# A change to a kernel

A Trainium2 kernel in raw Bass. Each change is traced through the code before it is run; then its result is given, and at the end why.

## The inputs

From the reference program:

~~~python
D_MODEL = 1024
BATCH = 1
SEQ = 128
DEPTH = 4
DEC_BATCH = 1
DEC_SEQ = 128
PAST_LEN = 128
GRID_W = 64
N_MIXERS = 3
N_POOL_LAYERS = (DEPTH + 2) // 3
N_ATTN_LAYERS = (DEPTH + 1) // 3
N_FOURIER_LAYERS = DEPTH // 3
POOL_WINDOWS = (2, 4, 8, 16)
POOL_GROUPS = 4
POOL_CH = D_MODEL // POOL_GROUPS
HEAD_DIM = 64
N_HEADS = D_MODEL // HEAD_DIM
WIN_ROWS = 8
WIN_COLS = 16
FOURIER_GROUPS = 4
N_EXPERTS = 16
N_EXPERT_GROUPS = 4
EXPERTS_PER_GROUP = N_EXPERTS // N_EXPERT_GROUPS
TOP_K = 2
D_EXPERT = 512
EPS = 1e-6
ATTN_SCALE = HEAD_DIM ** -0.5
kernel_name = 'hybrid_pool_natten_fourier_moe_dit_step'
_drawn_inputs = setup_inputs
def setup_inputs(seed: int = 0) -> dict:
    key = jax.random.key(seed)
    kk = jax.random.split(key, 24)
    D = D_MODEL
    def nrm(k, shape, s):
        return jax.random.normal(k, shape, jnp.float32) * s
    return {
        'x_prompt': nrm(kk[0], (BATCH, SEQ, D), 1.0),
        'x_sample': nrm(kk[1], (DEC_BATCH, DEC_SEQ, D), 1.0),
        'cache_k': nrm(kk[2], (DEC_BATCH, N_ATTN_LAYERS, PAST_LEN, N_HEADS, HEAD_DIM), 1.0),
        'cache_v': nrm(kk[3], (DEC_BATCH, N_ATTN_LAYERS, PAST_LEN, N_HEADS, HEAD_DIM), 1.0),
        'c': nrm(kk[4], (DEC_BATCH, D), 1.0),
        'c_ctx': nrm(kk[5], (D,), 1.0),
        'ada_w': nrm(kk[6], (DEPTH, D, 6 * D), 0.5 * D ** -0.5),
        'ada_b': nrm(kk[7], (DEPTH, 6 * D), 0.01),
        'norm1_g': 1.0 + nrm(kk[8], (DEPTH, D), 0.1),
        'norm2_g': 1.0 + nrm(kk[9], (DEPTH, D), 0.1),
        'pool_w': nrm(kk[10], (N_POOL_LAYERS, POOL_GROUPS, POOL_CH, POOL_CH), POOL_CH ** -0.5),
        'pool_scale': 1.0 + nrm(kk[11], (N_POOL_LAYERS, D), 0.1),
        'attn_wqkv': nrm(kk[12], (N_ATTN_LAYERS, D, 3 * D), D ** -0.5),
        'attn_wo': nrm(kk[13], (N_ATTN_LAYERS, D, D), D ** -0.5),
        'attn_rpb': nrm(kk[14], (N_ATTN_LAYERS, N_HEADS, 2 * WIN_ROWS - 1, 2 * WIN_COLS - 1), 0.1),
        'fourier_w': nrm(kk[15], (N_FOURIER_LAYERS, D, D), D ** -0.5),
        'router_w': nrm(kk[16], (D, N_EXPERTS), D ** -0.5),
        'router_b': nrm(kk[17], (N_EXPERTS,), 0.01),
        'moe_w_gate': nrm(kk[18], (DEPTH, N_EXPERTS, D, D_EXPERT), D ** -0.5),
        'moe_w_up': nrm(kk[19], (DEPTH, N_EXPERTS, D, D_EXPERT), D ** -0.5),
        'moe_w_down': nrm(kk[20], (DEPTH, N_EXPERTS, D_EXPERT, D), D_EXPERT ** -0.5),
        'final_norm_g': 1.0 + nrm(kk[21], (D,), 0.1),
    }
def setup_inputs(seed=0):
    import zlib
    import numpy as np
    out = dict(_drawn_inputs(seed))
    spreads = {}
    factors = {}
    for name, (base, spread) in spreads.items():
        noise = np.random.default_rng([zlib.crc32(name.encode()), seed]).standard_normal(out[name].shape)
        drawn = base * np.exp(spread * noise) if base else spread * noise
        out[name] = __import__('jax').numpy.asarray(drawn.astype(out[name].dtype))
    for name, factor in factors.items():
        out[name] = (out[name] * factor).astype(out[name].dtype)
    return out
~~~

## The kernel

This version passes the check below. Parts that the changes do not touch are left out, as marked.

~~~python
from contextlib import ExitStack
import numpy as np
import concourse.bass as bass
from concourse import mybir
F32 = mybir.dt.float32
F32R = mybir.dt.float32r
I32 = mybir.dt.int32
ALU = mybir.AluOpType
ACT = mybir.ActivationFunctionType
AX_X = mybir.AxisListType.X
P = 128
D = 1024
DB = D // P
SEQ = 128
NSEQ = 2
T = NSEQ * SEQ
DEPTH = 4
HEADS = 16
HD = 64
PAIRS = HEADS // 2
E = 16
GROUP = 4
NG = E // GROUP
# ... lines 24 to 33 left out
HALF = D // 2
RING = 12
UNIT = 2048
THIRDS = 3
# ... lines 38 to 51 left out
GROUP_UNITS = [
    (kind, e, h)
    for block, e in (("gu", 0), ("gu", 1), ("dn", 0), ("gu", 2), ("dn", 1), ("gu", 3), ("dn", 2), ("dn", 3))
    for kind, h in ([("gate", 0), ("up", 0), ("gate", 1), ("up", 1)] if block == "gu" else [("dn", 0), ("dn", 1)])
]
# ... lines 57 to 62 stand in the diff
    FIRST_OF_LAYER.append(_n)
    for _u in BEFORE_EXPERTS[_l]:
        UNIT_AT[_u] = _n
# ... lines 66 to 73 stand in the diff
SQUARES = [2, 8, 3, 4, 3, 4, 3, 8, 3]
SQUARES_BY = [sum(SQUARES[:n + 1]) for n in range(2 * DEPTH + 1)]
# ... lines 76 to 78 left out
C_IDENT, C_TRI, C_ONES, C_IOTA, C_SEL = 0, 128, 256, 384, 512
C_LIMITS, C_BEFORE, C_THRESH, C_PARTS, C_END = 1024, 1027, 1043, 1083, 1099
VALS = NSEQ * NG + NSEQ
def host_constants():
    i = np.arange(P)
    base = np.zeros((P, C_END), np.float32)
# ... lines 85 to 114 left out
    four[:, P:2 * P] = -np.sin(wn) / np.sqrt(SEQ)
    c = np.arange(256)
    wc = 2 * np.pi * np.outer(c, c) / 256
# ... lines 118 to 125 stand in the diff
          pool_scale, attn_wqkv, attn_wo, attn_rpb, fourier_w, router_w, router_b, moe_w_gate, moe_w_up,
          moe_w_down, final_norm_g, k_base, k_pool, k_attn, k_four,
          y_prompt, y_sample, new_cache_k, new_cache_v):
    ctx = ExitStack()
    with ctx:
        def sb(name, shape, dt=F32, stack=ctx):
            return stack.enter_context(nc.sbuf_tensor(name, shape, dt))
        def sem(name):
            return ctx.enter_context(nc.semaphore(name))
        x = sb("x", [P, NSEQ, D])
        ring = sb("ring", [P, RING, UNIT])
# ... lines 137 to 145 left out
        y = gb[:, 0, :].rearrange("p (s d) -> p s d", s=NSEQ)
        g2x = sb("g2x", [P, NSEQ, HALF])
# ... lines 148 to 154 stand in the diff
        rt = sb("rt", [P, NSEQ])
        rs = sb("rs", [P, NSEQ])
        newton = sb("newton", [P, NSEQ])
        posx = sb("posx", [P, MAX_ROUNDS * NG + 1, NSEQ, GROUP])
        gx = sb("gx", [P, NG, NSEQ, GROUP])
# ... lines 160 to 168 stand in the diff
        r_den = sb("r_den", [P, NSEQ])
# ... lines 170 to 175 stand in the diff
        iota = const[:, C_IOTA:C_IOTA + SLOTS]
        limits = const[:, C_LIMITS:C_LIMITS + 3]
        before = const[:, C_BEFORE:C_BEFORE + 16]
# ... lines 179 to 181 left out
        with ExitStack() as moe:
            hT = sb("hT", [P, DB, T], F32, moe)
            xh = sb("xh", [P, NSEQ, D], F32, moe)
            h_hi = sb("h_hi", [P, NSEQ, D], F32R, moe)
# ... lines 186 to 192 stand in the diff
        with ExitStack() as moe2:
            sb("moe2_hT", [P, DB, T], F32, moe2)
            y_hi = sb("y_hi", [P, NSEQ, HALF], F32R, moe2)
            y_lo = sb("y_lo", [P, NSEQ, HALF], F32R, moe2)
        with ExitStack() as at:
            sb("at_hT", [P, DB, T], F32, at)
            soft = sb("soft", [P, 2, 2, 3 * P], F32, at)
            pT = sb("pT", [P, 2, 2, 3 * P], F32, at)
            qT = sb("qT", [P, DB, T], F32, at)
            kT = sb("kT", [P, DB, T], F32, at)
# ... lines 203 to 212 stand in the diff
        with ExitStack() as pl:
# ... lines 214 to 234 stand in the diff
        s_x_in = sem("s_x_in")
        s_rw_in = sem("s_rw_in")
        s_zero = sem("s_zero")
        s_vt = sem("s_vt")
# ... lines 239 to 244 stand in the diff
        s_psr = sem("s_psr")
        s_rows = sem("s_rows")
        s_adat = sem("s_adat")
        s_mod = sem("s_mod")
        s_grow = sem("s_grow")
# ... lines 250 to 254 left out
        s_ms = sem("s_ms")
# ... lines 256 to 266 left out
        s_kc = sem("s_kc")
# ... lines 268 to 294 left out
        s_lg = sem("s_lg")
        s_sig = sem("s_sig")
        s_tok = sem("s_tok")
        s_thi = sem("s_thi")
        s_tlo = sem("s_tlo")
        s_mask = sem("s_mask")
        s_pos = sem("s_pos")
# ... lines 302 to 311 stand in the diff
        s_xg = sem("s_xg")
        s_oht = sem("s_oht")
        s_ohs = sem("s_ohs")
        s_guc = sem("s_guc")
# ... lines 316 to 332 left out
        def bank_before(i):
            return max((k for k in range(i) if JOB_BANK[k] == JOB_BANK[i]), default=None)
# ... lines 335 to 358 stand in the diff
                for v, (kind, e, h) in enumerate(GROUP_UNITS):
# ... lines 360 to 372 stand in the diff
                with sp.If(n > 1):
                    with sp.Fori(NG, n * NG) as k:
                        group(l, base, k)
                base = sp.snap(base + n * NG)
            for s in range(NSEQ):
                for r in range(2):
                    sp.wait_ge(s_yo, 2 * s + r + 1)
                    cols = slice(r * HALF, (r + 1) * HALF)
                    sp.dma_start((y_prompt, y_sample)[s][0][:, cols], x[:, s, cols]).then_inc(s_out, 16)
            sp.wait_ge(s_out, 64)
        @block.gpsimd
        def _(pool):
            def ada_bias(t):
# ... lines 386 to 388 left out
                for j in range(4):
                    at = cc * UNIT + j * 512
                    pool.dma_start(adabr[32 * j:32 * j + NSEQ, t % 2, :],
# ... lines 392 to 402 stand in the diff
            ada_bias(0)
            ada_bias(1)
# ... lines 405 to 420 left out
            for r in range(2):
                for kr in range(2):
                    src = bass.AP(tensor=bias_dram.tensor, offset=(kr - r + 1) * P,
                                  ap=[[1, GRID_W], [3 * P, HEADS], [1, GRID_W]])
                    pool.dma_start(braw[r * GRID_W:(r + 1) * GRID_W, :, kr * GRID_W:(kr + 1) * GRID_W], src).then_inc(s_bias, 16)
# ... lines 426 to 430 left out
            for t in range(8, 10):
                ada_bias(t)
# ... lines 433 to 438 stand in the diff
            pool.wait_ge(s_ms, 6)
            pool.dma_start(kpool[:, :, :].rearrange("p g t -> p (g t)"), k_pool).then_inc(s_kc, 16)
            pool.wait_ge(s_pos, DEPTH)
            pool.dma_start(gain[:, :], final_norm_g.partition_broadcast(P)).then_inc(s_kc, 16)
        @block.scalar
        def _(ac):
# ... lines 445 to 451 left out
            ac.wait_ge(s_zero, 4)
# ... lines 453 to 456 left out
            def square(src, s, i, at, wide):
                nc.scalar.activation(xh[:, s, at:at + wide], src, ACT.Square, accum_out=ssq[:, s, i:i + 1]).then_inc(s_sq, 1)
            def normed_rows(n, src):
# ... lines 460 to 464 left out
                for r in range(2):
                    nc.scalar.activation(xh[:, 0, r * HALF:(r + 1) * HALF], src[r], ACT.Copy, scale=rs[:, 0:1]).then_inc(s_xha, 1)
# ... lines 467 to 477 left out
            def modulated(l, which, n):
                ac.wait_ge(s_mod, 3 * l + (1 if which == 0 else 3))
                for j in (0, 2):
                    ac.wait_ge(s_hp, 4 * TURNED_BEFORE[n] + j + 1)
                    for b in (2 * j, 2 * j + 1):
                        for s in range(NSEQ):
                            at = (b % 2) * T + s * SEQ
                            ins = nc.scalar.activation(hT[:, b, s * SEQ:(s + 1) * SEQ], ps[:, HT_BANKS[n % 2][j], at:at + SEQ],
# ... lines 486 to 570 left out
            def token_sums(l):
                ac.wait_ge(s_mod, 3 * l + 1)
                for b in range(0, DB, 2):
                    ac.wait_ge(s_f1, b + 1)
                    for s in range(NSEQ):
                        ins = nc.scalar.activation(fsum[:, :, b, s * SEQ:(s + 1) * SEQ],
                                                   ps[:, b % 3, s * T:(s + 1) * T].rearrange("p (i n) -> p i n", i=2),
                                                   ACT.Copy, scale=amul[:, l, 0, b, s:s + 1])
                    ins.then_inc(s_f1a, 1)
            def fourier(l):
                for g in range(4):
                    ac.wait_ge(s_f2, g + 1)
                    nc.scalar.activation(fT[:, 2 * g:2 * g + 2, :], ps[:, SPECTRUM_BANKS[g], :].rearrange("p (d t) -> p d t", d=2),
                                         ACT.Copy).then_inc(s_f2a, 1)
                gate_rows(l)
                projected(l)
            def router(l):
# ... lines 588 to 590 left out
                def high(i):
                    ac.wait_ge(s_tok, 4 * l + i + 1)
                    m = (i % 2) * 64
                    nc.scalar.activation(h_hi[:, i // 2, :].rearrange("p (b m) -> p b m", b=DB)[:, :, m:m + 64],
                                         ps[:, TOKEN_BANKS[i], :].rearrange("p (m b) -> p b m", b=DB), ACT.Copy).then_inc(s_thi, 1)
                high(0)
                ac.wait_ge(s_lg, l + 1)
# ... lines 598 to 600 left out
                    high(i)
                nc.scalar.preload_act_table(ACT.Silu)
# ... lines 603 to 608 stand in the diff
                                         ps[:, (B_G, B_T)[j % 2], :], ACT.Copy).then_inc(s_xg, 1)
                def copy_gate_up(e):
                    ac.wait_ge(s_used, used(EXPERTS_AT[l] + AT_IN_GROUP[("up", e, 1)], l, it))
                    nc.scalar.activation(gu[:, :, :], ps[:, B_GU, :].rearrange("p (m j) -> p j m", j=FB),
                                         ACT.Copy).then_inc(s_guc, 1)
# ... lines 614 to 617 left out
                def high_y(e):
                    if e > 0 or not first:
                        ac.wait_ge(s_cmb, it4 + e)
                    for s in range(NSEQ):
# ... lines 622 to 631 stand in the diff
                    high_y(e - 1)
                    silu(e)
                copy_gate_up(GROUP - 1)
# ... lines 635 to 675 left out
        def _(v):
            links = [0]
            def link(ins):
                links[0] += 1
                ins.then_inc(s_link, 1)
                v.wait_ge(s_link, links[0])
# ... lines 682 to 687 stand in the diff
                v.wait_ge(s_sq, SQUARES_BY[n])
                if PIECES[n] == 1:
                    link(v.tensor_copy(ss[:, :], ssq[:, :, 0]))
                else:
                    link(v.tensor_reduce(ss[:, :], ssq[:, :, 0:PIECES[n]], AX_X, ALU.add))
                v.tensor_scalar(ms[:, :], ss[:, :], 1.0 / D, EPS, ALU.mult, ALU.add).then_inc(s_ms, 1)
# ... lines 694 to 697 left out
                v.scalar_tensor_tensor(rs[:, :], newton[:, :], 1.5, rs[:, :], ALU.add, ALU.mult).then_inc(s_rs, 1)
# ... lines 699 to 701 left out
            def normed_rows():
                for r in range(2):
                    v.tensor_scalar(xh[:, 1, r * HALF:(r + 1) * HALF], X_ROWS[r], rs[:, 1:2], None, ALU.mult).then_inc(s_xhd, 1)
# ... lines 705 to 711 left out
            def modulated(l, which, n):
                v.wait_ge(s_mod, 3 * l + (1 if which == 0 else 3))
                for j in (1, 3):
                    v.wait_ge(s_hp, 4 * TURNED_BEFORE[n] + j + 1)
                    for b in (2 * j, 2 * j + 1):
                        for s in range(NSEQ):
                            at = (b % 2) * T + s * SEQ
                            ins = v.tensor_scalar(hT[:, b, s * SEQ:(s + 1) * SEQ], ps[:, HT_BANKS[n % 2][j], at:at + SEQ],
                                                  amul[:, l, which, b, s:s + 1], mods[:, l, 3 * which * DB + b, s:s + 1],
                                                  ALU.mult, ALU.add)
                    ins.then_inc(s_hd, 1)
            def ada_rows(t, l, base):
                v.wait_ge(s_used, used(UNIT_AT[("ada", t, ADA_UNITS - 1)], l, base))
                v.wait_ge(s_adab[t % 2], 64 * (t // 2 + 1))
                v.tensor_tensor(rows[:, :], ps[:, B_ADA, :], adabr[:, t % 2, :], ALU.add).then_inc(s_rows, 1)
                of, cc = t // THIRDS, t % THIRDS
                if cc > 0:
                    v.wait_ge(s_rows, t + 1)
# ... lines 730 to 736 stand in the diff
                of, cc = t // THIRDS, t % THIRDS
                v.wait_ge(s_adat, t + 1)
                ins = v.tensor_copy(mods[:, of, cc * 16:(cc + 1) * 16, :].rearrange("p (j m) s -> p j m s", j=4),
                                    ps[:, B_ADA, :].rearrange("p (m j r) -> p j m r", m=4, j=4)[:, :, :, 0:NSEQ])
                if cc == 1:
                    ins.then_inc(s_mod, 1)
                else:
                    link(ins)
                    which = cc // 2
                    gain = vecs[:, 16 + which * 32 + of * DB:16 + which * 32 + (of + 1) * DB]
                    v.scalar_tensor_tensor(amul[:, of, which, :, :], mods[:, of, (1 + 3 * which) * DB:(2 + 3 * which) * DB, :], 1.0,
                                           gain.unsqueeze(2).to_broadcast([P, DB, NSEQ]), ALU.add, ALU.mult).then_inc(s_mod, 1)
            def add_piece(bank_piece, gate, piece):
                link(v.tensor_tensor(gate, bank_piece, gate, ALU.mult))
                v.tensor_tensor(piece, piece, gate, ALU.add).then_inc(s_xr, 1)
            def mixer_pool(l):
                j = l // 3
                v.wait_ge(s_z, 3 * j + 2)
                v.tensor_copy(ztok[:, 1, :, :].rearrange("p s n -> p (s n)"), ps[:, B_ACC + 1, :]).then_inc(s_zd, 1)
                v.wait_ge(s_used, used(UNIT_AT[("pool", j, 0)], l, bases[l]))
                v.tensor_copy(ztok[:, 3, :, :].rearrange("p s n -> p (s n)"), ps[:, B_ACC + 3, :]).then_inc(s_zd, 1)
            def pool_added(l):
                j = l // 3
                v.wait_ge(s_gb, 4 * (l + 1))
                for g in range(4):
                    v.wait_ge(s_pm, 4 * j + g + 1)
                    cols = slice(g * 256, (g + 1) * 256)
                    add_piece(ps[:, B_ACC + g, :].rearrange("p (s n) -> p s n", s=NSEQ), gb[:, :, cols],
                              x[:, :, cols])
            def projected(l, name, done_before, banks):
                for cc in range(2):
                    cols = slice(cc * HALF, (cc + 1) * HALF)
# ... lines 769 to 774 left out
            def attention(l):
# ... lines 776 to 792 left out
                def normalise(hp):
# ... lines 794 to 796 left out
                    for half, (a, b) in enumerate(((0, P), (P, 3 * P))):
                        r = mstat[:, par, 0, half:4:2].unsqueeze(2).to_broadcast([P, 2, b - a])
                        ins = v.tensor_tensor(soft[:, par, :, a:b], soft[:, par, :, a:b], r, ALU.mult)
# ... lines 800 to 846 left out
            def token_sums(l):
                v.wait_ge(s_mod, 3 * l + 1)
                for b in range(1, DB, 2):
                    v.wait_ge(s_f1, b + 1)
                    for s in range(NSEQ):
                        ins = v.tensor_scalar(fsum[:, :, b, s * SEQ:(s + 1) * SEQ],
# ... lines 853 to 855 left out
                    if b % 4 == 3:
                        v.wait_ge(s_f1a, (b + 1) // 2)
                        v.wait_ge(s_f1d, (b + 1) // 2)
                        first = fsum[:, 0, b - 3:b + 1, :].rearrange("p b (s n) -> p b s n", s=NSEQ)[:, :, :, 0]
# ... lines 860 to 871 left out
            def router(l):
# ... lines 873 to 880 left out
                at = 0
                for i in range(3):
                    m = 3 - i
                    ins = v.tensor_tensor(r_pair[:, :, at:at + m], sel[:, :, i:i + 1].to_broadcast([P, NSEQ * NG, m]),
# ... lines 885 to 899 left out
                v.tensor_tensor(mask.rearrange("p s (g e) -> p (s g) e", e=GROUP), r_top[:, 0:NSEQ * NG, :],
                                best.unsqueeze(2).to_broadcast([P, NSEQ * NG, GROUP]), ALU.mult).then_inc(s_mask, 1)
# ... lines 902 to 913 left out
            def after_first_places(l):
                mask, sc, pm = r_mask[:, :, :], r_sc[:, :, :], r_pm[:, :, :, :]
                link(v.tensor_tensor(r_w[:, :, :], sc, mask, ALU.mult))
                link(v.tensor_reduce(r_den[:, :], r_w[:, :, :], AX_X, ALU.add))
                link(v.reciprocal(r_den[:, :], r_den[:, :]))
# ... lines 919 to 925 stand in the diff
                    v.tensor_scalar(posx[:, r * NG:(r + 1) * NG, :, :], pm.rearrange("p s g e -> p g s e"),
                                    -1.0 - SLOTS * r, None, ALU.add)
# ... lines 928 to 930 left out
                v.tensor_scalar(rounds[:, l:l + 1], r_cnt[:, 4:5], 1.0, None, ALU.add).then_inc(s_rounds, 1)
                v.wait_ge(s_rounds, l + 1)
            bases = [0]
            for l in range(DEPTH):
# ... lines 935 to 977 left out
                def onehots(group, count):
# ... lines 979 to 982 left out
                    v.wait_ge(s_oh, count)
                def onehots_again(group):
                    pos = posx[:, :, :, :].rearrange("p k s e -> p (k s e)")[:, bass.ds(group * 8, 8)]
# ... lines 986 to 994 stand in the diff
                                        ps[:, B_T, :].rearrange("p (j c) -> p j c", c=P)[:, :, SLOTS:2 * SLOTS],
                                        ALU.mult).then_inc(s_prod, 1)
                    def output(e):
                        v.wait_ge(s_used, used(EXPERTS_AT[l] + AT_IN_GROUP[("dn", e, 1)], l, it))
                        v.wait_ge(s_y, it8 + (2 * GROUP + 2 * e))
                        for s in range(NSEQ):
                            v.scalar_tensor_tensor(y[:, s, :], ps[:, B_Y, :], gslot[:, e:e + 1], g2x[:, s, :],
                                                   ALU.mult, ALU.mult).then_inc(s_yf, 1)
                    def low_y(e):
                        if e > 0 or not first:
                            v.wait_ge(s_cmb, it4 + e)
# ... lines 1006 to 1016 stand in the diff
                        if e == GROUP - 2:
                            product(GROUP - 1)
# ... lines 1019 to 1021 left out
                v.wait_ge(s_posx, 1)
# ... lines 1023 to 1028 stand in the diff
                    ada_mods(3)
                v.wait_ge(s_g2x, 2 * (l + 1))
# ... lines 1031 to 1038 left out
            for s in range(NSEQ):
                for r in range(2):
                    cols = slice(r * HALF, (r + 1) * HALF)
                    src = ps[:, B_ACC + r, :] if s == 0 else x[:, s, cols]
                    v.scalar_tensor_tensor(x[:, s, cols], src, rs[:, s:s + 1], gain[:, cols],
                                           ALU.mult, ALU.mult).then_inc(s_yo, 1)
# ... lines 1045 to 1052 stand in the diff
                for i in range(a, b):
                    w = unit(UNIT_AT[("ada", t, i)], l, base)
# ... lines 1055 to 1057 left out
                    mm.then_inc(s_used, 1)
# ... lines 1059 to 1066 left out
            def normed(n):
                for j in range(4):
# ... lines 1069 to 1073 left out
                    for b in (2 * j, 2 * j + 1):
                        for s in range(NSEQ):
                            at = (b % 2) * T + s * SEQ
# ... lines 1077 to 1085 left out
            def first_gates(l, s):
# ... lines 1087 to 1089 left out
                for j in range(2):
                    at = C_SEL + (2 * s + j) * P
# ... lines 1092 to 1143 left out
            def attention(l, base):
                def room(i):
                    if i == 1:
                        sums_out(l)
                    k = bank_before(i)
                    if k is not None:
                        emptied(k)
# ... lines 1151 to 1162 left out
                def by_channel(i, w, n):
                    room(i)
                    for d in range(2):
                        for b in range(DB):
                            at = (b % 4) * 512 + (2 * n + d) * P
# ... lines 1168 to 1170 left out
                def by_token(i, w, s):
                    room(i)
                    for b in range(DB):
                        at = (b % 4) * 512
# ... lines 1175 to 1182 left out
                def scores(hp):
                    if hp >= 1:
                        pe.wait_ge(s_exp, 4 * hp)
                    for i, (q, keys) in enumerate(((qT[:, hp, 0:SEQ], kT[:, hp, 0:SEQ]), (qT[:, hp, SEQ:T], kT[:, hp, SEQ:T]),
                                                   (qT[:, hp, SEQ:T], ckT[:, hp, :]))):
                        for e in range(2):
                            part = slice(e * HD, (e + 1) * HD)
# ... lines 1190 to 1328 left out
            def router(l, base):
# ... lines 1330 to 1336 left out
                def by_token(i):
                    s, half = i // 2, i % 2
# ... lines 1339 to 1376 left out
            for l in range(DEPTH):
# ... lines 1378 to 1415 left out
                    ada_turn(10)
                router(l, base)
# ... lines 1418 to 1425 stand in the diff
                        for d in range(2):
                            b = 2 * j + d
                            n2 = 0
                            for h in (h_hi, h_lo):
                                for s in range(NSEQ):
                                    mm = pe.matmul(ps[:, (B_G, B_T)[j % 2], d * 256:(d + 1) * 256], h[:, s, b * P:(b + 1) * P],
                                                   onehot[:, s, :, 0:SLOTS], start=(n2 == 0), stop=(n2 == 3))
# ... lines 1433 to 1442 stand in the diff
                                pe.wait_ge(s_xg, it4 + (b // 2 + 1))
                            mg = pe.matmul(ps[0:SLOTS, B_GU, :], xg[:, b, e, :], wg[:, i * F:(i + 1) * F],
# ... lines 1445 to 1447 left out
                        mg.then_inc(s_used, 1)
                        mu.then_inc(s_used, 1)
# ... lines 1450 to 1474 stand in the diff
                            mm = pe.transpose(ps[:, B_T, j * P:(j + 1) * P], gu[:, j, :], ident)
                        mm.then_inc(s_turn, 1)
# ... lines 1477 to 1487 stand in the diff
                                    mm = pe.matmul(ps[r * SLOTS:(r + 1) * SLOTS, B_Y, :], act[:, j, :],
                                                   w[:, i * D + r * HALF:i * D + (r + 1) * HALF],
                                                   start=(j == 0), stop=(j == FB - 1))
                            mm.then_inc(s_used, 1)
                    def combine(e, it8, ago=0):
                        for s in range(NSEQ):
                            pe.wait_ge(s_y, it8 + (2 * GROUP * (1 - ago) + 2 * e + s + 1))
# ... lines 1495 to 1501 stand in the diff
                    gather(0)
                    gather(1)
# ... lines 1504 to 1562 left out
~~~

## The check

Each version is built for the chip and then run in the instruction-level simulator with its race detector on. The run must end, and the outputs must be finite and agree with the reference within bounds. A version can fail by a data race, a semaphore race, a deadlock, NaN or inf, wrong values, a read of memory that it has not written, or a refusal by the build. The simulator fills memory that was never written with NaN and refuses most reads of bytes that still belong to an earlier tile.

## Change 1, to the kernel above

~~~diff
--- before.py
+++ after.py
@@ -57,6 +57,9 @@
 NU = len(GROUP_UNITS)
 AT_IN_GROUP = {u: i for i, u in enumerate(GROUP_UNITS)}
 LAYER_UNITS = NG * NU
+SIDES = {0: "spare", 7: "rows", 9: "channels"}
+SIDE_UNITS = {GROUP_UNITS[i]: side for i, side in SIDES.items()}
+RING_UNITS = [i for i in range(NU) if i not in SIDES]
 UNIT_AT, EXPERTS_AT, FIRST_OF_LAYER = {}, [], []
 _n = 0
 for _l in range(DEPTH):
@@ -66,8 +69,23 @@
         _n += 1
     EXPERTS_AT.append(_n)
     _n += LAYER_UNITS
+def place(u, l):
+    v = u - EXPERTS_AT[l]
+    return u - len(SIDES) * l - sum(1 for i in SIDES if i < v)
+def place_later(u, l):
+    return u - len(SIDES) * (l + 1)
+USE_OF = {}
+for _l in range(DEPTH):
+    for _u in range(FIRST_OF_LAYER[_l], EXPERTS_AT[_l] + NU):
+        if _u - EXPERTS_AT[_l] not in SIDES:
+            USE_OF[place(_u, _l)] = _u
+    for _u in range(EXPERTS_AT[_l] + NU, EXPERTS_AT[_l] + LAYER_UNITS):
+        USE_OF[place_later(_u, _l)] = _u
 B_GU, B_T, B_Y, B_G, B_ACC = 0, 1, 2, 3, 4
 B_ADA = B_G
+TURNED_BANKS = [B_T, B_Y, B_G]
+GATES_W = 2 * GROUP
+TURNED_W = SEQ + GATES_W
 HT_BANKS = [[0, 1, 2, 0], [B_ACC, B_ACC + 1, B_ACC + 2, B_ACC + 3]]
 B_PART, B_LOG, TOKEN_BANKS = 0, B_Y, [B_ACC, B_ACC + 1, B_ACC + 2, B_T]
 GATE_BANKS = [[(0, 1, 2), (0, 1, 1)], [(0, 1, 6), (0, 1, 7)], [(0, 1, 2), (0, 1, 2)], [(0, 1, 2), (0, 1, 1)]]
@@ -118,8 +136,8 @@
     both = np.concatenate([np.cos(wc), np.sin(wc)], axis=1) / 16.0
     four[:, 2 * P:] = both.reshape(2, P, 512).transpose(1, 0, 2).reshape(P, 1024)
     return {"k_base": base, "k_pool": pool.reshape(P, 512), "k_attn": attn.reshape(P, 256), "k_four": four}
-def landed(u, l, base):
-    return base * 32 + (16 * (u // RING + 1) - 128 * l)
+def landed(at, l, base):
+    return base * 32 + (16 * (at // RING + 1) - 128 * l)
 def used(u, l, base):
     return base * NU + (u + 1 - LAYER_UNITS * l)
 def build(nc, x_prompt, x_sample, cache_k, cache_v, c, c_ctx, ada_w, ada_b, norm1_g, norm2_g, pool_w,
@@ -148,7 +166,6 @@
         grow = sb("grow", [P, 2, 512])
         rows = sb("rows", [P, 512])
         adabr = sb("adabr", [P, 2, 512])
-        psr = sb("psr", [P, 512])
         ssq = sb("ssq", [P, NSEQ, 4])
         ss = sb("ss", [P, NSEQ])
         ms = sb("ms", [P, NSEQ])
@@ -160,9 +177,10 @@
         rounds = sb("rounds", [P, DEPTH], I32)
         r_sc = sb("r_sc", [P, NSEQ, E])
         r_val = sb("r_val", [P, VALS, GROUP])
-        r_pair = sb("r_pair", [P, NSEQ * NG, 6])
         r_ge = sb("r_ge", [P, VALS, 16])
         r_by = sb("r_by", [P, 2, VALS, GROUP])
+        r_pair = r_by[:, :, :, :].rearrange("p i n e -> p (i n e)")[:, 0:NSEQ * NG * 6].rearrange("p (n i) -> p n i", i=6)
+        mstat = r_ge[:, 0:2, 0:12].rearrange("p a (i n) -> p a i n", i=3)
         r_top = sb("r_top", [P, VALS, GROUP])
         r_mask = sb("r_mask", [P, NSEQ, E])
         r_w = sb("r_w", [P, NSEQ, E])
@@ -170,6 +188,9 @@
         r_pm = sb("r_pm", [P, NSEQ, NG, GROUP])
         r_cnt = sb("r_cnt", [P, 8])
         gslot = sb("gslot", [P, GROUP])
+        spare = sb("spare", [P, UNIT])
+        gpair = sb("gpair", [P, GROUP, 2])
+        idg = sb("idg", [P, NSEQ, TURNED_W], F32R)
         ident = const[:, C_IDENT:C_IDENT + P]
         tri = const[:, C_TRI:C_TRI + P]
         ones = const[:, C_ONES:C_ONES + P]
@@ -186,7 +207,7 @@
             h_lo = sb("h_lo", [P, NSEQ, D], F32R, moe)
             xg = sb("xg", [P, DB, GROUP, SLOTS], F32, moe)
             onehot = sb("onehot", [P, NSEQ, GROUP, P], F32R, moe)
-            onehotT = sb("onehotT", [P, GROUP, T], F32R, moe)
+            onehotT = sb("onehotT", [P, GROUP * NSEQ, TURNED_W], F32R, moe)
             gu = sb("gu", [P, FB, P], F32, moe)
             sg = sb("sg", [P, FB, SLOTS], F32, moe)
             act = sb("act", [P, FB, SLOTS], F32, moe)
@@ -203,10 +224,10 @@
             vtok = sb("vtok", [P, NSEQ, D], F32, at)
             ckT = sb("ckT", [P, DB, SEQ], F32, at)
             o_first = sb("o_first", [P, 4, T], F32, at)
+            sb("at_experts", [P, 64], F32, at)
             ck = sb("ck", [P, D], F32, at)
             cv = sb("cv", [P, D], F32, at)
             kattn = sb("kattn", [P, 2, P], F32, at)
-            mstat = sb("mstat", [P, 2, 3, 4], F32, at)
         with ExitStack() as at2:
             sb("at2_hT", [P, DB, T], F32, at2)
             braw = sb("braw", [P, HEADS, P], F32, at2)
@@ -214,21 +235,28 @@
             sb("pl_hT", [P, DB, T], F32, pl)
             sb("pl_xh", [P, NSEQ, D], F32, pl)
             ztok = sb("ztok", [P, 4, NSEQ, 256], F32, pl)
-            sb("pl_experts", [P, 8 * D], F32, pl)
+            sb("pl_experts", [P, 7 * D + 64], F32, pl)
+            psr_first = sb("psr_first", [P, 512], F32, pl)
             kpool = sb("kpool", [P, 4, P], F32, pl)
             vrow = sb("vrow", [P, P], F32, pl)
             rpad = sb("rpad", [HEADS, 3, P], F32, pl)
+        with ExitStack() as last:
+            sb("last_experts", [P, 13 * D + 64], F32, last)
+            gain = sb("gain", [P, D], F32, last)
+        sides = {"spare": spare[:, :], "rows": xh[:, :, :].rearrange("p s d -> p (s d)"),
+                 "channels": hT[:, :, :].rearrange("p b t -> p (b t)")}
         with ExitStack() as fr:
             sb("fr_hT", [P, DB, T], F32, fr)
             sb("fr_xh", [P, NSEQ, D], F32, fr)
             fsum = sb("fsum", [P, 2, DB, T], F32, fr)
             fT = sb("fT", [P, DB, T], F32, fr)
-            sb("fr_experts", [P, 4 * D], F32, fr)
+            sb("fr_experts", [P, 3 * D + 64], F32, fr)
             kfour = sb("kfour", [P, 2 * P + 1024], F32, fr)
+            psr_last = sb("psr_last", [P, 512], F32, fr)
+        psr = {0: psr_first, DEPTH - 1: psr_last}
         part_sums = xh[:, 0, 0:T]
         oT = [o_first[:, b, :] if b < 4 else hT[:, b, :] for b in range(DB)]
         knew = ck
-        gain = hT[:, 0:4, :].rearrange("p b t -> p (b t)")
         ps = ctx.enter_context(nc.psum_tensor("ps", [P, 8, 512], F32))
         bias_dram = nc.dram_tensor("bias_rows", [HEADS, 3, P], F32, kind="Internal").ap()
         s_vec_in = sem("s_vec_in")
@@ -239,6 +267,7 @@
         s_vecs = sem("s_vecs")
         s_cact = sem("s_cact")
         s_slot = [sem(f"s_slot{k}") for k in range(RING)]
+        s_side = {side: sem(f"s_side_{side}") for side in sides}
         s_used = sem("s_used")
         s_issue = sem("s_issue")
         s_adab = [sem(f"s_adab{k}") for k in range(2)]
@@ -302,10 +331,9 @@
         s_posx = sem("s_posx")
         s_rounds = sem("s_rounds")
         s_oh = sem("s_oh")
-        s_gx = sem("s_gx")
+        s_idg = sem("s_idg")
         s_oh2 = sem("s_oh2")
-        s_gs = sem("s_gs")
-        s_gse = sem("s_gse")
+        s_gslot = sem("s_gslot")
         s_yf = sem("s_yf")
         s_yh = sem("s_yh")
         s_ga = sem("s_ga")
@@ -335,24 +363,45 @@
         block = ctx.enter_context(nc.Block())
         @block.sync
         def _(sp):
-            def load(u, src):
-                sp.dma_start(ring[:, u % RING, :], src).then_inc(s_slot[u % RING], 16)
-            def load_wide(u, src):
-                sp.dma_start(ring[:, u % RING, :].rearrange("p (b n) -> p b n", n=512), src).then_inc(s_slot[u % RING], 16)
+            def load(at, src):
+                sp.dma_start(ring[:, at % RING, :], src).then_inc(s_slot[at % RING], 16)
+            def load_wide(at, src):
+                sp.dma_start(ring[:, at % RING, :].rearrange("p (b n) -> p b n", n=512), src).then_inc(s_slot[at % RING], 16)
+            def room(at, l, base):
+                if at >= RING:
+                    sp.wait_ge(s_used, used(USE_OF[at - RING], l, base))
             def before_experts(l, base):
                 for n, (kind, a, b) in enumerate(BEFORE_EXPERTS[l]):
-                    u = FIRST_OF_LAYER[l] + n
-                    if u >= RING:
-                        sp.wait_ge(s_used, used(u - RING, l, base))
+                    at = place(FIRST_OF_LAYER[l] + n, l)
+                    room(at, l, base)
                     if kind == "ada":
                         t = a % THIRDS
-                        load(u, ada_w[a // THIRDS, b * P:(b + 1) * P, t * UNIT:(t + 1) * UNIT])
+                        load(at, ada_w[a // THIRDS, b * P:(b + 1) * P, t * UNIT:(t + 1) * UNIT])
                     elif kind == "pool":
-                        sp.dma_start(ring[:, u % RING, :].rearrange("p (g b d) -> p g b d", g=4, b=2),
-                                     pool_w[a].rearrange("g (b p) d -> p g b d", p=P)).then_inc(s_slot[u % RING], 16)
+                        sp.dma_start(ring[:, at % RING, :].rearrange("p (g b d) -> p g b d", g=4, b=2),
+                                     pool_w[a].rearrange("g (b p) d -> p g b d", p=P)).then_inc(s_slot[at % RING], 16)
                     else:
                         w = {"qkv": attn_wqkv, "wo": attn_wo, "four": fourier_w}[kind][0]
-                        load_wide(u, w.rearrange("(b p) n -> p b n", p=P)[:, 4 * b:4 * b + 4, a * 512:(a + 1) * 512])
+                        load_wide(at, w.rearrange("(b p) n -> p b n", p=P)[:, 4 * b:4 * b + 4, a * 512:(a + 1) * 512])
+            def half(kind, l, e, h):
+                w = {"gate": moe_w_gate, "up": moe_w_up, "dn": moe_w_down}[kind]
+                return w[l, e, :, :].rearrange("(p b) n -> p (b n)", p=P)[:, h * UNIT:(h + 1) * UNIT]
+            def load_side(i, l):
+                kind, e, h = GROUP_UNITS[i]
+                side = SIDES[i]
+                sp.dma_start(sides[side], half(kind, l, e, h)).then_inc(s_side[side], 16)
+            def first_group(l, base):
+                load_side(0, l)
+                for n, i in enumerate(RING_UNITS):
+                    if n == RING:
+                        sp.wait_ge(s_lg, l + 1)
+                        load_side(7, l)
+                        sp.wait_ge(s_tok, 4 * (l + 1))
+                        load_side(9, l)
+                    kind, e, h = GROUP_UNITS[i]
+                    at = place(EXPERTS_AT[l] + i, l)
+                    room(at, l, base)
+                    load(at, half(kind, l, e, h))
             def group(l, base, k):
                 it = sp.snap(base + k)
                 e0 = sp.snap((k & (NG - 1)) * GROUP)
@@ -360,13 +409,12 @@
                     u = EXPERTS_AT[l] + v
                     sp.wait_ge(s_used, used(u - RING, l, it))
                     sp.sem_inc(s_issue, 1)
-                    w = {"gate": moe_w_gate, "up": moe_w_up, "dn": moe_w_down}[kind]
-                    flat = w[l, e0 + e, :, :].rearrange("(p b) n -> p (b n)", p=P)
-                    load(u, flat[:, h * UNIT:(h + 1) * UNIT])
+                    load(place_later(u, l), half(kind, l, e0 + e, h))
             base = 0
             for l in range(DEPTH):
                 before_experts(l, base)
-                with sp.Fori(0, NG) as k:
+                first_group(l, base)
+                with sp.Fori(1, NG) as k:
                     group(l, base, k)
                 sp.wait_ge(s_rounds, l + 1)
                 n = sp.value_load(rounds[0:1, l:l + 1], min_val=1, max_val=MAX_ROUNDS)
@@ -392,11 +440,11 @@
                                    ada_b[l, at:at + 512].partition_broadcast(NSEQ)).then_inc(s_adab[t % 2], 16)
             def pool_scale_rows(j):
                 for i in range(2):
-                    pool.dma_start(psr[32 * i:32 * i + NSEQ, :],
+                    pool.dma_start(psr[3 * j][32 * i:32 * i + NSEQ, :],
                                    pool_scale[j, i * 512:(i + 1) * 512].partition_broadcast(NSEQ)).then_inc(s_psr, 16)
             nc.gpsimd.memset(cact[:, :, :], 0.0).then_inc(s_zero, 1)
             nc.gpsimd.memset(adabr[:, :, :], 0.0).then_inc(s_zero, 1)
-            nc.gpsimd.memset(psr[:, :], 0.0).then_inc(s_zero, 1)
+            nc.gpsimd.memset(psr[0][:, :], 0.0).then_inc(s_zero, 1)
             nc.gpsimd.memset(rw[:, :, :], 0.0).then_inc(s_zero, 1)
             nc.gpsimd.memset(rpad[:, :, :], 0.0).then_inc(s_pad, 1)
             pool.wait_ge(s_zero, 4)
@@ -433,6 +481,8 @@
             pool.wait_ge(s_kv, 32)
             pool.wait_ge(s_ms, 4)
             pool.dma_start(kfour[:, :], k_four).then_inc(s_kc, 16)
+            nc.gpsimd.memset(psr[DEPTH - 1][:, :], 0.0).then_inc(s_zero, 1)
+            pool.wait_ge(s_zero, 5)
             pool_scale_rows(1)
             ada_bias(10)
             ada_bias(11)
@@ -603,6 +653,7 @@
             def group(l, it, first):
                 it4 = ac.snap(it * 4)
                 it8 = ac.snap(it * 8)
+                it3 = ac.snap(it * 3)
                 for j in range(4):
                     ac.wait_ge(s_ga, it4 + (j + 1))
                     nc.scalar.activation(xg[:, 2 * j:2 * j + 2, :, :].rearrange("p b e s -> p (b e s)"),
@@ -622,10 +673,11 @@
                         ac.wait_ge(s_yf, it8 + (2 * e + s + 1))
                         nc.scalar.activation(y_hi[:, s, :], y[:, s, :], ACT.Copy).then_inc(s_yh, 1)
                 copy_gate_up(0)
-                for i in range(2):
-                    ac.wait_ge(s_oht, it * 2 + (i + 1))
-                    nc.scalar.activation(onehotT[:, 2 * i:2 * i + 2, :].rearrange("p e t -> p (e t)"),
-                                         ps[:, (B_G, B_T)[i], :], ACT.Copy).then_inc(s_ohs, 1)
+                for i in range(3):
+                    n = min(3, GROUP * NSEQ - 3 * i)
+                    ac.wait_ge(s_oht, it3 + (i + 1))
+                    nc.scalar.activation(onehotT[:, 3 * i:3 * i + n, :].rearrange("p e t -> p (e t)"),
+                                         ps[:, TURNED_BANKS[i], 0:n * TURNED_W], ACT.Copy).then_inc(s_ohs, 1)
                 silu(0)
                 for e in range(1, GROUP - 1):
                     copy_gate_up(e)
@@ -682,6 +734,8 @@
             v.wait_ge(s_vt, 1)
             v.tensor_copy(vecs[:, :], ps[:, 0, 0:80]).then_inc(s_vecs, 1)
             v.memset(posx[:, MAX_ROUNDS * NG, :, :], -1.0).then_inc(s_posx, 1)
+            for s in range(NSEQ):
+                v.tensor_copy(idg[:, s, 0:SEQ], ident).then_inc(s_idg, 1)
             v.memset(grow[:, :, :], 0.0).then_inc(s_y, 2 * GROUP)
             v.wait_ge(s_vecs, 1)
             def norm_chain(n):
@@ -730,7 +784,7 @@
                 half = slice(0, 64) if cc == 1 else slice(64, 128)
                 if cc == 1 and KINDS[of] == 0:
                     v.wait_ge(s_psr, 32 * (of // 3 + 1))
-                    v.tensor_tensor(grow[half, of % 2, :], rows[half, :], psr[half, :], ALU.mult).then_inc(s_grow, 1)
+                    v.tensor_tensor(grow[half, of % 2, :], rows[half, :], psr[of][half, :], ALU.mult).then_inc(s_grow, 1)
                 elif cc > 0:
                     v.tensor_copy(grow[half, of % 2, :], rows[half, :]).then_inc(s_grow, 1)
             def ada_mods(t):
@@ -919,7 +973,7 @@
                 for s in range(NSEQ):
                     ins = v.tensor_scalar(gx[:, :, s, :], r_w[:, s, :].rearrange("p (g e) -> p g e", g=NG),
                                           r_den[:, s:s + 1], None, ALU.mult)
-                ins.then_inc(s_gx, 1)
+                link(ins)
             def rounds_of(l):
                 pm = r_pm[:, :, :, :]
                 for r in range(1, MAX_ROUNDS):
@@ -986,9 +1040,16 @@
                     v.tensor_tensor(onehot[:, :, :, SLOTS:P].rearrange("p s e c -> p (s e) c"),
                                     iota.unsqueeze(1).to_broadcast([P, 8, SLOTS]),
                                     pos.unsqueeze(2).to_broadcast([P, 8, SLOTS]), ALU.is_equal).then_inc(s_oh2, 1)
+                def gate_columns(group, count):
+                    gate = gx[:, :, :, :].rearrange("p g s e -> p (g s e)")[:, bass.ds(group * 8, 8)].rearrange("p (s e) -> p s e", s=NSEQ)
+                    cols = idg[:, :, SEQ:TURNED_W].rearrange("p s (e i) -> p s e i", i=2)
+                    v.tensor_copy(cols[:, :, :, 0], gate).then_inc(s_idg, 1)
+                    v.wait_ge(s_idg, count * 2 + (NSEQ - 1))
+                    v.tensor_tensor(cols[:, :, :, 1], gate, cols[:, :, :, 0].bitcast(F32), ALU.subtract).then_inc(s_idg, 1)
                 def group(it, k_next, first):
                     it4 = v.snap(it * 4)
                     it8 = v.snap(it * 8)
+                    it3 = v.snap(it * 3)
                     def product(e):
                         v.wait_ge(s_silu, it4 + (e + 1))
                         v.tensor_tensor(act[:, :, :], sg[:, :, :],
@@ -1006,11 +1067,18 @@
                         for s in range(NSEQ):
                             v.wait_ge(s_yh, it8 + (2 * e + s + 1))
                             v.tensor_tensor(y_lo[:, s, :], y[:, s, :], y_hi[:, s, :].bitcast(F32), ALU.subtract).then_inc(s_y, 1)
-                    v.wait_ge(s_gs, it + 1)
-                    v.tensor_copy(gslot[:, :], ps[:, B_Y, 0:GROUP]).then_inc(s_gse, 1)
-                    v.wait_ge(s_oht, it * 2 + 2)
+                    v.wait_ge(s_ohs, it3 + 3)
+                    flat = onehotT[:, :, :].rearrange("p e t -> p (e t)").bitcast(F32)
+                    per = NSEQ * TURNED_W + 2
+                    of = [bass.AP(tensor=flat.tensor, offset=flat.offset + s * TURNED_W + SEQ, ap=[flat.ap[0], [per, GROUP], [1, 2]])
+                          for s in range(NSEQ)]
+                    v.tensor_tensor(gpair[:, :, :], of[0], of[1], ALU.add).then_inc(s_gslot, 1)
+                    v.wait_ge(s_gslot, it * 2 + 1)
+                    v.tensor_tensor(gslot[:, :], gpair[:, :, 0], gpair[:, :, 1], ALU.add).then_inc(s_gslot, 1)
                     onehots(k_next, it + (l + 2))
                     onehots_again(k_next)
+                    gate_columns(v.snap(k_next & (NG - 1)), it + (l + 2))
+                    v.wait_ge(s_gslot, it * 2 + 2)
                     product(0)
                     for e in range(GROUP):
                         output(e)
@@ -1023,6 +1091,7 @@
                 onehots(0, base + (l + 1))
                 onehots_again(0)
                 after_first_places(l)
+                gate_columns(0, base + (l + 1))
                 rounds_of(l)
                 if l == 0:
                     ada_rows(3, 0, 0)
@@ -1045,8 +1114,10 @@
         @block.tensor
         def _(pe):
             def unit(u, l, base):
-                pe.wait_ge(s_slot[u % RING], landed(u, l, base))
-                return ring[:, u % RING, :]
+                return passed(place(u, l), l, base)
+            def passed(at, l, base):
+                pe.wait_ge(s_slot[at % RING], landed(at, l, base))
+                return ring[:, at % RING, :]
             def ada(t, a, b, l, base):
                 if a == 0 and t > 0:
                     pe.wait_ge(s_mod, t)
@@ -1418,8 +1489,17 @@
                 def group(it, g, first):
                     it4 = pe.snap(it * 4)
                     it8 = pe.snap(it * 8)
+                    it3 = pe.snap(it * 3)
                     oh = pe.snap(it + (l + 1))
-                    at = EXPERTS_AT[l]
+                    def half(kind, e, h):
+                        u = EXPERTS_AT[l] + AT_IN_GROUP[(kind, e, h)]
+                        if not first:
+                            return passed(place_later(u, l), l, it)
+                        if (kind, e, h) in SIDE_UNITS:
+                            side = SIDE_UNITS[(kind, e, h)]
+                            pe.wait_ge(s_side[side], 16 * (l + 1))
+                            return sides[side]
+                        return unit(u, l, it)
                     def gather(j):
                         if j >= 2:
                             pe.wait_ge(s_xg, it4 + (j - 1))
@@ -1433,10 +1513,9 @@
                                     n2 += 1
                         mm.then_inc(s_ga, 1)
                     def gate_up(e, h):
-                        ug, uu = at + AT_IN_GROUP[("gate", e, h)], at + AT_IN_GROUP[("up", e, h)]
                         if e > 0 and h == 0:
                             pe.wait_ge(s_guc, it4 + e)
-                        wg, wu = unit(ug, l, it), unit(uu, l, it)
+                        wg, wu = half("gate", e, h), half("up", e, h)
                         for i in range(4):
                             b = 4 * h + i
                             if e == 0 and b % 2 == 0:
@@ -1450,25 +1529,20 @@
                     def turn_onehots():
                         pe.wait_ge(s_oh2, oh)
                         pe.wait_ge(s_xg, it4 + 4)
-                        pe.wait_ge(s_gx, l + 1)
-                        gate = gx[:, :, :, :].rearrange("p g s e -> p (g s e)")[:, bass.ds(g * 8, 8)]
-                        for e in range(GROUP):
-                            for s in range(NSEQ):
-                                at2 = (e % 2) * T + s * SEQ
-                                mm = pe.transpose(ps[:, (B_G, B_T)[e // 2], at2:at2 + SEQ], onehot[:, s, e, :].bitcast(F32), ident)
-                            if e % 2:
-                                mm.then_inc(s_oht, 1)
+                        pe.wait_ge(s_idg, oh * 2 + NSEQ)
                         if first:
                             pe.wait_ge(s_rounds, l + 1)
-                        for e in range(GROUP):
-                            for s in range(NSEQ):
-                                mm = pe.matmul(ps[:, B_Y, e:e + 1], onehot[:, s, e, :].bitcast(F32), gate[:, s * 4 + e:s * 4 + e + 1],
-                                               start=(s == 0), stop=(s == 1))
-                        mm.then_inc(s_gs, 1)
+                        for i in range(GROUP * NSEQ):
+                            e, s = i // NSEQ, i % NSEQ
+                            at2 = (i % 3) * TURNED_W
+                            mm = pe.matmul(ps[:, TURNED_BANKS[i // 3], at2:at2 + TURNED_W], onehot[:, s, e, :], idg[:, s, :],
+                                           start=True, stop=True)
+                            if i % 3 == 2 or i == GROUP * NSEQ - 1:
+                                mm.then_inc(s_oht, 1)
                     def turn(e):
                         pe.wait_ge(s_guc, it4 + (e + 1))
                         if e == 0:
-                            pe.wait_ge(s_ohs, it * 2 + 2)
+                            pe.wait_ge(s_ohs, it3 + 1)
                         else:
                             pe.wait_ge(s_prod, it4 + e)
                         for j in range(FB):
@@ -1477,11 +1551,11 @@
                     def down(e):
                         pe.wait_ge(s_prod, it4 + (e + 1))
                         if e == 0:
-                            pe.wait_ge(s_gse, it + 1)
+                            pe.wait_ge(s_ohs, it3 + 2)
                         else:
                             pe.wait_ge(s_yf, it8 + 2 * e)
                         for h in range(2):
-                            w = unit(at + AT_IN_GROUP[("dn", e, h)], l, it)
+                            w = half("dn", e, h)
                             for i in range(2):
                                 j = 2 * h + i
                                 for r in range(2):
@@ -1495,7 +1569,7 @@
                             for of in (y_hi, y_lo):
                                 for r in range(2):
                                     part = slice(r * SLOTS, (r + 1) * SLOTS)
-                                    mm = pe.matmul(ps[:, B_ACC + 2 * s + r, :], onehotT[part, e, s * SEQ:(s + 1) * SEQ],
+                                    mm = pe.matmul(ps[:, B_ACC + 2 * s + r, :], onehotT[part, NSEQ * e + s, 0:SEQ],
                                                    of[part, s, :], start=False, stop=False, skip_group_check=True)
                         mm.then_inc(s_cmb, 1)
                     pe.wait_ge(s_oh, oh)
~~~

### Trace

1. The diff in order.
 - Tables: `SIDES` {0, 7, 9}; `place`, `place_later` and `USE_OF` renumber ring positions. `TURNED_BANKS` = 1, 2, 3; `TURNED_W` = 136.
 - `landed` takes a ring position.
 - SBUF: `psr` splits into `psr_first` and `psr_last`. `r_pair` becomes a view of `r_by`, `mstat` a view of `r_ge`. `spare`, `gpair` and `idg` are new, `onehotT` is [8, 136], `gain` moves, and the fillers change.
 - Semaphores: `s_side`, `s_idg` and `s_gslot` come; `s_gx`, `s_gs` and `s_gse` go.
 - Sync: `first_group` loads 21 ring units and 3 side units; `group` starts at 1.
 - GpSimd: second `psr` memset, `s_zero` 5.
 - Scalar: three `onehotT` copies.
 - Vector: `idg`, `gate_columns`, `gslot` from `onehotT`.
 - Tensor: `half`, eight matmuls in `turn_onehots`, new waits on `s_ohs`, combine index.

2. Ring numbering. NU is 4*4 + 4*2 = 24. Group 0 takes positions E-3l to E-3l+20, where E is `EXPERTS_AT[l]`. Group k >= 1 sits at E+24k+v-3(l+1), so group 1 starts at E-3l+21: no gap. 24k is a multiple of 12, so the slot is fixed and the count grows 32k, which `landed(..., it)` adds as `it * 32`. The next layer's `place` subtracts 3(l+1), which matches.

3. Room. For group 1, v = 0 the slot's former position is E+12-3(l+1). In group 0 that is unit 12, since unit 12 has all three sides before it. `used(u - RING, l, it)` with it = base+1 gives base*24 + E+12+1-96l, which is unit 12. v = 11 gives unit 23. Side uses still increment `s_used`, so 24 per group stands. Across a layer, `USE_OF` yields the last group's unit, and extra rounds enter through `base*NU`.

4. Can the sync queue block? It issues 12 ring units, then waits `s_lg` and `s_tok`, then loads units 7 and 9, then the 13th ring unit. PE meets 7 at `gate_up(1, 1)` and 9 at `down(0)`. The first 12 room waits concern earlier units; router results need no expert weight. No cycle appears.

5. Side memory. `spare` is rewritten without its own wait, but the queue has passed waits for the previous layer's groups 1 to 3, far beyond unit 0's `s_used`. `rows` is xh, 2048 floats, and `moe2` lays `y_hi` and `y_lo` over exactly those 2048. Does `high_y(0)` overwrite unit 7 before PE reads it? ACT calls `copy_gate_up(1)` first, which waits `used` of ("up", 1, 1), unit 7 itself, then `high_y(0)`. `y_lo` follows `s_yh`. Closed. `channels` is hT; its printed PE consumers are the router's, with `s_tok` 4(l+1) awaited. Router lines 1330 to 1376 are partly left out; the last `part_sums` read is not printed. Each side has one DMA per layer, waited at 16*(l+1).

6. Offsets in floats. The moe stack is 5*2048 + 1024 + 1088 + 512 + 256 + 256 = 13376 with SLOTS 64 and FB 4. The fillers reach it: pl 6144+7232, fr 10240+3136, at 13312+64, last 13*1024+64. `gain` is [13376, 14400), clear of experts. It covers `psr_first` and kpool; `s_pos` at DEPTH comes after layer 3's mixer and its norm. kfour [13376, 14656) and `psr_last` [14656, 15168) fall on ck [13376, 14400) and cv [14400, 15424); GpSimd waits `s_kv` 32 and `s_ms` 4, layer 1's second norm, after attention's reads. kpool's reload waits `s_ms` 6, past fourier.

7. New overlap: ck now covers `psr_first` and kpool, where the former ck (13312 to 14336) ended where kpool began. Does ck's load wait for layer 0's mixer? Lines 405 to 420 and 426 to 430, which would hold that load, are left out. cv already overlapped kpool before, so a mixer wait must exist for cv; whether ck stands after it is not printed. This stays open.

8. Space. Persistent: +2048 +8 +272 -512 -48 = +1768 floats, 7072 B; the union goes from 15640 to 15680 floats. The allocations in lines 137 to 145 are left out, so the total against 208 KiB cannot be formed. It is tight: ring 98304, union 62720, x, y's gb and `spare` 8192 each already give 185600 B.

9. `psr`. The fifth `s_zero` increment follows the wait for 4, and DMA into `psr_last` waits 5. The read uses `psr[of]` with of 0 or 3; `s_psr` reaches 32 per pool layer. Closed.

10. Views. `mstat` is r_ge[0:2, 0:12], 24 of 160 floats; attention and router are separated by the layer's dependency chain. `r_pair` needs 48 of r_by's 80 floats. Group scores from pairs must precede ranking of VALS; the `r_by` writes are in left-out lines.

11. `idg` counts. Two identity copies give 2. First `gate_columns`, count 1: copy gives 3, wait 1*2+1 = 3, subtract gives 4. PE oh = 1 waits 4. The next, count 2: wait 5, then 6; PE oh = 2 waits 6. The last group of a layer makes one surplus call, as `onehots` does, so l+1 in the count matches. ident's arrival is implied by `s_vt`, a transpose through it. The VectorE page says the pipeline flush does not make same-engine read-after-write safe; here the `s_idg` wait and `link(ins)` on gx supply semaphores.

12. Turned matmuls. i = 0..2 in B_T, 3..5 in B_Y, 6..7 in B_G; offsets 0, 136, 272, end 408 <= 512. `s_oht` rises at i = 2, 5, 7. All are single-shot `start=True`; the PSUM page says the clear affects bits, not data, so neighbours survive. Operands are both F32R and written as F32R. ACT copies 408, 408 and 272 columns.

13. Bank reuse. `turn(0)` writes B_T after `s_ohs` 1, `down(0)` writes B_Y after 2. Next group's gather writes B_G: it waits `s_oh`, which DVE raises only after `s_ohs` it3+3. Could the earlier B_Y user still be read? The previous group's `output(3)` needs an ordering before `turn_onehots`; the old gate matmul hit B_Y in the same function after the same `s_xg` wait, and ACT's `high_y` waits on `s_yf`; its last call is left out.

14. Overwrites. DVE writes `idg` and `onehot` after `s_ohs` 3, hence after all eight matmuls. ACT's next `onehotT` write follows `s_oht`, which follows `s_idg`, which follows DVE's gpair read. `combine` waits `s_y`, raised after DVE passed `s_ohs` 3.

15. Gate values. For e, s the address is s*136+128+274e = (2e+s)*136+128+2e; e = 3, s = 1 ends at 1087 of 1088. That is the hi/lo pair of expert e. Sum over s, wait `s_gslot` it*2+1, sum hi+lo, wait it*2+2 before `output`. Counts are two per group. Both slot halves of `onehot` are filled, so 128 partitions are valid.

16. Deadlock again: DVE now waits on ACT's third copy, which needs `copy_gate_up(0)` and PE's matmuls; PE needs `s_rounds` and `s_idg`, raised before DVE enters the group. No cycle. `s_issue` is incremented less often; no waiter is printed.

17. Weighing: no printed line shows a fault. Open are ck's unseen load wait (a possible race) and the space total. The riskiest new access is unit 7 in xh under `y_hi`, closed by `copy_gate_up(1)`'s wait. A pass is forecast.

Verdict before the run: it passes the check (chance of passing: 71 in 100).

### Result

The version passed the check. It also gave the right result on a Trainium2 chip.

## Why change 1 passed

A near version failed with a data race:

~~~text
RaceCondition: Single-core race (core 0)
WRITE(gu) without proper synchronization with prior op WRITE(kfour) that updates s_kc to 32, but this WRITE only waited on s_kc >= 16. The prior op is SDMA packets on SWDGE queue 0 (qPoolDynamic) engines 0,1,2,3,4,5,6,7,8,9,10,11,12,13,14,15 (#54 on engine 0).
Prior Instruction I-2355 :  PL DMACopy wait:S[s_ms]>=4 out=[dt.float32@kfour_set:[[1280, 128], [1, 1280]]] in=[dt.float32@in_k_four_dram_set:[[1280, 128], [1, 1280]]] queue=qPoolDynamic mode=Copy oob_is_err=True cce_op=AluOpType.bypass single_packet=False ant_dge_precooked=False  update:S[s_kc]+=16
[cut]
~~~

From that version to this one:

~~~diff
--- before.py
+++ after.py
@@ -236,5 +236,5 @@
             sb("pl_xh", [P, NSEQ, D], F32, pl)
             ztok = sb("ztok", [P, 4, NSEQ, 256], F32, pl)
-            sb("pl_experts", [P, 7 * D + 256], F32, pl)
+            sb("pl_experts", [P, 7 * D + 64], F32, pl)
             psr_first = sb("psr_first", [P, 512], F32, pl)
             kpool = sb("kpool", [P, 4, P], F32, pl)
@@ -242,5 +242,5 @@
             rpad = sb("rpad", [HEADS, 3, P], F32, pl)
         with ExitStack() as last:
-            sb("last_experts", [P, 13 * D + 256], F32, last)
+            sb("last_experts", [P, 13 * D + 64], F32, last)
             gain = sb("gain", [P, D], F32, last)
         sides = {"spare": spare[:, :], "rows": xh[:, :, :].rearrange("p s d -> p (s d)"),
@@ -251,5 +251,5 @@
             fsum = sb("fsum", [P, 2, DB, T], F32, fr)
             fT = sb("fT", [P, DB, T], F32, fr)
-            sb("fr_experts", [P, D + 256], F32, fr)
+            sb("fr_experts", [P, 3 * D + 64], F32, fr)
             kfour = sb("kfour", [P, 2 * P + 1024], F32, fr)
             psr_last = sb("psr_last", [P, 512], F32, fr)
~~~

The place most easily broken is the reuse of expert memory by constants prefetched during the experts. The expert stack is 5*2048 + 1024 + 1088 + 512 + 256 + 256 = 13376 floats. `sb("fr_experts", [P, 3 * D + 64], F32, fr)` makes 10240 + 3136 = 13376, so `kfour` starts where `act` ends, and `psr_last` follows it. Its DMA waits `s_ms` 4, layer 1's second norm, and may land while that layer's experts run.

The near version had `D + 256`. There `kfour` was [11520, 12800) while `gu` is [12352, 12864): 448 floats shared, and `onehotT` [11264, 12352) overlapped too. The message names this pair: `WRITE(gu)` had waited only `s_kc` >= 16, while `kfour`'s DMA brings `s_kc` to 32. The third hunk removes the overlap, so no wait is needed.

The deciding rule, from the code and the message, is that constants prefetched beside the experts and read only after them need bytes that the experts do not write, unless their DMA waits until the experts are done with the shared bytes. The DMA page says that a DMA's data has landed only at its full completion count, so `s_kc` >= 16 did not cover `kfour`; a wait for 32 would have ordered the two writes, but `gu` would then have overwritten the constants. Another new reuse also closes: unit 7 in `xh` is used before `y_hi` overwrites it, through `copy_gate_up(1)`'s wait. This version also gave the right result on the chip.

The trace in hindsight. The forecast was right. Step 6 decided it: it added the expert stack to 13376 and found the `fr` filler reaching it, exactly what the near version lacked. Step 17 ranked unit 7 in `xh` as riskiest, a different access, but its closing in step 5 holds. Step 4 is loose on one order: the code waits `s_lg`, loads unit 7, and only then waits `s_tok` and loads unit 9; its conclusion stands. 

Step 5 (router lines), step 7 (`ck`'s load), step 8 (space), step 10 (`r_by` writes) and step 13 (`high_y`'s last call) leaned on left-out lines. The pass settles step 8: the build found space. It also shows that the simulator found no race on `ck` in step 7, nor over the reuses left open in steps 5, 10 and 13, without printing the lines that order them.

To carry over. When a change grows an expert buffer and moves constants that are prefetched during the experts, add up both stacks in floats and check that each prefetched buffer starts at or past the end of the last expert buffer, or that its DMA waits until the experts are done with the shared bytes; a wait in the expert writer alone would end the race but overwrite the constants.
